# A change to a kernel

A Trainium2 kernel in Tile. Each change is traced through the code before it is run; then its result is given, and at the end why.

## The inputs

From the reference program:

~~~python
D_MODEL = 1024
BATCH = 1
SEQ = 512
DEPTH = 2
HEAD_DIM = 64
ROT_DIM = HEAD_DIM // 4
ROPE_THETA = 500000.0
NORM_EPS = 1e-6
D_FF = 2816
MOBA_HEADS = 8
MOBA_BLOCK = 256
MOBA_TOPK = 3
MOBA_Q_CHUNK = 64
MOBA_WIDTH = MOBA_HEADS * HEAD_DIM
GMLP_GROUPS = 8
GMLP_GROUP_DIM = 64
GMLP_CHUNK = 128
GMLP_WIDTH = GMLP_GROUPS * GMLP_GROUP_DIM
EVEN_IN = 3 * MOBA_WIDTH + 2 * GMLP_WIDTH
EVEN_OUT = MOBA_WIDTH + GMLP_WIDTH
DIFF_HEADS = 8
DIFF_QK_DIM = HEAD_DIM
DIFF_V_DIM = 2 * HEAD_DIM
DIFF_QK_WIDTH = DIFF_HEADS * 2 * DIFF_QK_DIM
DIFF_WIDTH = DIFF_HEADS * DIFF_V_DIM
ODD_IN = 2 * DIFF_QK_WIDTH + DIFF_WIDTH
DIFF_Q_BLOCK = 128
N_EVEN = (DEPTH + 1) // 2
N_ODD = DEPTH // 2
kernel_name = 'hybrid_moba_gmlp_diffattn_macaron'
_gather_blocks = jax.vmap(jax.vmap(lambda tab, idx: tab[idx]))
_drawn_inputs = setup_inputs
def setup_inputs(seed: int = 0) -> dict:
    key = jax.random.key(seed)
    ks = iter(jax.random.split(key, 32))
    nrm = lambda shape, scale: jax.random.normal(next(ks), shape, jnp.float32) * scale
    gain = lambda shape: 1.0 + nrm(shape, 0.02)
    return {
        'x': nrm((BATCH, SEQ, D_MODEL), 1.0),
        'ffn_pre_norm': gain((DEPTH, D_MODEL)),
        'ffn_pre_w_gate': nrm((DEPTH, D_MODEL, D_FF), D_MODEL ** -0.5),
        'ffn_pre_w_up': nrm((DEPTH, D_MODEL, D_FF), D_MODEL ** -0.5),
        'ffn_pre_w_down': nrm((DEPTH, D_FF, D_MODEL), D_FF ** -0.5),
        'mix_norm': gain((DEPTH, D_MODEL)),
        'ffn_post_norm': gain((DEPTH, D_MODEL)),
        'ffn_post_w_gate': nrm((DEPTH, D_MODEL, D_FF), D_MODEL ** -0.5),
        'ffn_post_w_up': nrm((DEPTH, D_MODEL, D_FF), D_MODEL ** -0.5),
        'ffn_post_w_down': nrm((DEPTH, D_FF, D_MODEL), D_FF ** -0.5),
        'even_w_in': nrm((N_EVEN, D_MODEL, EVEN_IN), D_MODEL ** -0.5),
        'even_w_out': nrm((N_EVEN, EVEN_OUT, D_MODEL), EVEN_OUT ** -0.5),
        'gmlp_ln_g': gain((N_EVEN, GMLP_GROUPS, GMLP_GROUP_DIM)),
        'gmlp_ln_b': nrm((N_EVEN, GMLP_GROUPS, GMLP_GROUP_DIM), 0.02),
        'gmlp_w_s': nrm((N_EVEN, GMLP_GROUPS, GMLP_CHUNK, GMLP_CHUNK), GMLP_CHUNK ** -0.5),
        'gmlp_b_s': 1.0 + nrm((N_EVEN, GMLP_GROUPS, GMLP_CHUNK), 0.02),
        'odd_w_in': nrm((N_ODD, D_MODEL, ODD_IN), D_MODEL ** -0.5),
        'odd_w_out': nrm((N_ODD, DIFF_WIDTH, D_MODEL), DIFF_WIDTH ** -0.5),
        'diff_lambda_q1': nrm((N_ODD, DIFF_QK_DIM), 0.1),
        'diff_lambda_k1': nrm((N_ODD, DIFF_QK_DIM), 0.1),
        'diff_lambda_q2': nrm((N_ODD, DIFF_QK_DIM), 0.1),
        'diff_lambda_k2': nrm((N_ODD, DIFF_QK_DIM), 0.1),
        'diff_subln_g': gain((N_ODD, DIFF_V_DIM)),
        'final_norm': gain((D_MODEL,)),
    }
def setup_inputs(seed=0):
    import zlib
    import numpy as np
    out = dict(_drawn_inputs(seed))
    spreads = {}
    factors = {'ffn_pre_norm': 4.38,
     'mix_norm': 2.799,
     'ffn_post_norm': 5.684,
     'gmlp_ln_g': 21.991,
     'gmlp_ln_b': 22.312,
     'gmlp_b_s': 6.495,
     'diff_lambda_q2': 2.931,
     'diff_subln_g': 56.296,
     'final_norm': 8.488}
    for name, (base, spread) in spreads.items():
        noise = np.random.default_rng([zlib.crc32(name.encode()), seed]).standard_normal(out[name].shape)
        drawn = base * np.exp(spread * noise) if base else spread * noise
        out[name] = __import__('jax').numpy.asarray(drawn.astype(out[name].dtype))
    for name, factor in factors.items():
        out[name] = (out[name] * factor).astype(out[name].dtype)
    return out
~~~

## The kernel

This version passes the check below. Parts that the changes do not touch are left out, as marked.

~~~python
import math
from contextlib import ExitStack
import numpy as np
import concourse.bass as bass
import concourse.tile as tile
from concourse import mybir
from concourse.masks import make_identity
from concourse._compat import with_exitstack
F32 = mybir.dt.float32
F32R = mybir.dt.float32r
I32 = mybir.dt.int32
AF = mybir.ActivationFunctionType
OP = mybir.AluOpType
AX = mybir.AxisListType
P = 128
T = 512
D = 1024
KT = D // P
TT = T // P
FF = 2816
NF = FF // P
HF = NF // 2
EPS = 1e-6
BIG = 3.0e38
LAMBDA_INIT = 0.8 - 0.6 * math.exp(-0.3 * 1)
@with_exitstack
def trunk_kernel(ctx: ExitStack, tc: tile.TileContext, a, out):
    nc = tc.nc
    const = ctx.enter_context(tc.tile_pool(name="const", bufs=1))
    act = ctx.enter_context(tc.tile_pool(name="act", bufs=1))
    sm = ctx.enter_context(tc.tile_pool(name="sm", bufs=2))
    ps = ctx.enter_context(tc.tile_pool(name="ps", bufs=8, space=bass.MemoryType.PSUM))
    def bank(name):
        return ps.tile([P, 512], F32, name=name, tag="bank")
    BUFS = {"r2": 28, "h": 19, "tmp": 7, "row": 4}
    def t2k(tag, name, dt=F32):
        return act.tile([P, T], dt, name=name, tag=tag, bufs=BUFS[tag])
    def tmp(name, dt=F32):
        return t2k("tmp", name, dt)
    def w4(name, dt=F32):
        return act.tile([P, 2, T], dt, name=name, tag="w4", bufs=14)
    EB = 3
    EV = (2, 4, 5)
    EV0 = (5, 9, 10)
    OD = (3, 4, 6, 7, 9, 10)
    class Item:
        def __init__(self, loads, raw, pre=None, frees=1, free_pre=0, ahead=0, post=None):
            self.loads, self.raw, self.pre, self.frees, self.free_pre = loads, raw, pre, frees, free_pre
            self.ahead, self.post = ahead, post
    class Stream:
        def __init__(self):
            self.slots, self.items, self.pend = [], [], {}
            self.tokens, self.need, self.loaded, self.live = [], [], 0, 0
            self.pres, self.halves, self.cur, self.mids = 0, [], 0, []
            self.raws = 2
            self.rounded, self.moved = [], []
            self.behind = None
        def item(self, it):
            self.items.append(it)
            if not it.loads:
                self.need.append(len(self.tokens))
                return
            at = len(self.tokens) - it.ahead
            self.tokens[at:at] = it.loads
            self.need = [n + len(it.loads) if n > at else n for n in self.need]
            self.need.append(max(self.need[-1:] + [at + len(it.loads)]))
        def add(self, items, fn, dense=False, raws=2, ahead=3):
            first = len(self.items)
            for it in items:
                self.item(it)
            self.slots.append((first, len(self.items), fn, dense, raws, ahead))
        def later(self, n, fn, front=False):
            fns = self.pend.setdefault(self.cur + n, [])
            fns.insert(0 if front else len(fns), fn)
        def load(self, must, may):
            must = self.need[min(must, len(self.items)) - 1] if must else 0
            may = self.need[min(may, len(self.items)) - 1]
            while self.loaded < must or (self.loaded < may and self.live < self.raws):
                self.moved.append(self.tokens[self.loaded]())
                self.loaded += 1
                self.live += 1
        def pre_to(self, n):
            while self.pres < min(n, len(self.items)):
                it = self.items[self.pres]
                self.load(self.pres + 1, self.pres + 1)
                self.pres += 1
                if it.pre:
                    it.pre()
                self.live -= it.free_pre
        def split_to(self, n):
            while len(self.halves) < min(n, len(self.items)):
                i = len(self.halves)
                self.pre_to(i + 1)
                it = self.items[i]
                raw = it.raw()
                hi, lo = w4("w_hi", F32R), w4("w_lo", F32R)
                hi, lo = [t.rearrange("p n t -> p (n t)")[:, :raw.shape[1]] for t in (hi, lo)]
                self.rounded.append(nc.scalar.activation(hi, raw, AF.Copy))
                if self.behind is None:
                    nc.vector.tensor_sub(lo, raw, hi.bitcast(F32))
                else:
                    with tc.issue_after(self.behind.ins):
                        nc.vector.tensor_sub(lo, raw, hi.bitcast(F32))
                    self.behind = None
                self.live -= it.frees
# ... lines 106 to 108 left out
        def run(self):
            for i, (first, end, fn, dense, raws, ahead) in enumerate(self.slots):
                self.raws = raws
                if dense:
# ... lines 113 to 126 left out
        def step(self):
            self.cur += 1
            mids, self.mids = self.mids, []
            for aux in self.pend.pop(self.cur, []) + mids:
                aux()
        def drain(self):
            while self.pend or self.mids:
                self.step()
    st = Stream()
    def chunk(*srcs, mixed=None):
        keep = {}
        def load():
            t = w4("w_raw").rearrange("p n t -> p (n t)")
            o = 0
            if mixed:
                v = t.rearrange("p (e q c) -> p e q c", q=2, c=mixed)
                for q, s in enumerate(srcs):
                    done = nc.sync.dma_start(v[:, :, q], s.rearrange("p (e c) -> p e c", c=mixed))
                keep["raw"] = t
                return done
            for s in srcs:
                done = nc.sync.dma_start(t[:, o:o + s.shape[1]], s)
                o += s.shape[1]
            keep["raw"] = t[:, :o]
            return done
        return Item([load], lambda: keep["raw"])
    def mm3(o, sh, sl, mh, ml, first, last):
        nc.tensor.matmul(o, sh, mh, start=first, stop=False)
        nc.tensor.matmul(o, sh, ml, start=False, stop=False)
        nc.tensor.matmul(o, sl, mh, start=False, stop=last)
    gains = const.tile([P, 7, KT], F32, name="gains")
    nc.scalar.dma_start(gains, a["gains"])
    xs = act.tile([P, KT, T], F32, name="x")
# ... lines 160 to 162 left out
    nc.sync.dma_start(x[0], a["xT"][0])
    for q, s in enumerate(cuts):
        for c in range(2):
            (nc.sync if q + c else nc.scalar).dma_start(first_raws[c][:, s], a["gu0"][0, c][:, s])
# ... lines 167 to 175 left out
    neg_gains = const.tile([P, 7, KT], F32, name="neg_gains")
    nc.vector.tensor_scalar(neg_gains, gains, -1.0, None, op0=OP.mult)
    ident = const.tile([P, P], F32, name="ident")
    make_identity(nc, ident)
    eps1 = const.tile([P, 1], F32, name="eps1")
    nc.vector.memset(eps1, EPS)
    ones1 = const.tile([P, 1], F32, name="ones1")
    nc.vector.memset(ones1, 1.0)
    def rsqrt(dst, src, scale, n, plus=EPS):
        v, y, a, b = [sm.tile([P, n], F32, name=f"rs{i}") if n <= 32 else tmp(f"rs{i}") for i in range(4)]
# ... lines 186 to 196 left out
    class Norm:
        def __init__(self, idx):
            self.idx = idx
            self.hi, self.lo = {}, {}
            self.acc = self.row = None
        def gain(self, k):
            return gains[:, self.idx, k:k + 1]
        def split(self, k):
            g = self.gain(k)
            hi, lo = t2k("r2", "xh", F32R), t2k("r2", "xl", F32R)
            nc.scalar.activation(hi, x[k], AF.Copy, scale=g)
            self.rest_of = nc.vector.scalar_tensor_tensor(lo, x[k], g, hi.bitcast(F32), op0=OP.mult, op1=OP.subtract)
            self.hi[k], self.lo[k] = hi, lo
        def square(self, k):
            new = self.acc is None
            if new:
                self.acc = t2k("row", "acc")
            sq = self.acc if new else tmp("sq")
            nc.scalar.activation(sq, x[k], AF.Square)
            if not new:
                nc.vector.tensor_add(self.acc, self.acc, sq)
        def feed(self, k):
            self.split(k)
            self.square(k)
        def sums(self):
            pc = bank("pc")
            for t in range(TT):
                nc.tensor.matmul(pc[:, t:t + 1], self.acc[:, t * P:(t + 1) * P], ones1, start=True, stop=True)
            self.col = sm.tile([P, TT], F32, name="rcol", bufs=2)
            self.root = rsqrt(self.col, pc[:, :TT], 1.0 / D, TT)
        def spread(self):
            self.row = bcast_row(self.col, "R")
        def finish_soon(self, wait=1, gap=1):
            self.ready = st.cur + wait + gap
            st.later(wait, self.sums)
            st.later(wait + gap, self.spread)
    LO, HI = slice(0, 256), slice(256, 512)
    KLO, KHI = (0, 1, 2, 3), (4, 5, 6, 7)
    ORDER = (0, 4, 1, 5, 2, 6, 3, 7)
    class SevenNorm(Norm):
        def __init__(self, idx):
            super().__init__(idx)
            self.xt, self.rest = {}, {}
        def halves(self, t, src):
            nc.scalar.activation(t[:, 0], src, AF.Copy)
            nc.vector.tensor_sub(t[:, 1], src, t[:, 0].bitcast(F32))
        def whole(self, p):
            k, q = KLO[p], KHI[p]
            for c, i, s in ((1, k, LO), (2, q, LO), (3, q, HI)):
                self.xt[c, p] = (self.hi[i][:, s], self.lo[i][:, s])
# ... lines 247 to 268 left out
        def last_sums(self):
            for p in range(4):
                k = KLO[p]
                t = (self.hi[k][:, HI], self.lo[k][:, HI])
                nc.scalar.activation(t[0], self.rest[p], AF.Copy)
                nc.vector.tensor_sub(t[1], self.rest[p], t[0].bitcast(F32))
                self.xt[4, p] = t
    def bcast_row(col, name, keep_psum=False):
        pr = bank("pr")
        for t in range(TT):
            nc.tensor.transpose(pr[:, t * P:(t + 1) * P], col[:, t:t + 1].to_broadcast([P, P]), ident)
        if keep_psum:
            return pr
        row = t2k("row", name)
        nc.scalar.activation(row, pr, AF.Copy)
        return row
    def split(src, name, tag):
        return split_into(t2k(tag, name + "h", F32R), t2k(tag, name + "l", F32R), src)
    def split_into(hi, lo, src):
        nc.scalar.activation(hi, src, AF.Copy)
        nc.vector.tensor_sub(lo, src, hi.bitcast(F32))
        return hi, lo
    def project(b, w, norm, ks=range(KT)):
        for k in ks:
            s = slice(k * P, (k + 1) * P)
            mm3(b, w[0][:, s], w[1][:, s], norm.hi[k], norm.lo[k], k == 0, k == KT - 1)
    BANK = {1: "A", 6: "A", 7: "A", 4: "A", 2: "B", 5: "D", 3: "D"}
    class Seven:
        def __init__(self, n, order):
            self.n, self.order = n, order
            self.raw, self.bank = {}, {}
        def load(self, name, *quarters):
            def go():
                t = self.raw[name] = w4("w_raw").rearrange("p n t -> p (n t)")[:, :2 * self.n * P]
                for i, q in enumerate(quarters):
                    dst, src = self.source(t, *q)
                    if i == 0:
                        nc.sync.dma_start(dst, src)
                    else:
                        nc.gpsimd.dma_start(dst, src, accum_op=OP.add)
            return go
        def item(self, c):
            r = self.raw
            def raw(n):
                return lambda: r[n]
            def add(dst, other):
                return lambda: nc.vector.tensor_add(r[dst], r[dst], r[other])
            if c == 1:
                return Item([self.load("a11", (0, 0))], raw("a11"), frees=0)
            if c == 2:
                known = self.order > 1
                return Item([] if known else [self.load("a12", (0, 1))], raw("a12"), frees=int(known or self.order == 0))
            if c == 3:
                if self.order == 0:
                    return Item([], raw("z"))
                known = self.order == 1
                return Item([] if known else [self.load("a12", (0, 1))], raw("z"), add("z", "a12"), free_pre=int(known))
            if c == 4:
                return Item([self.load("a22", (1, 1))], raw("a22"))
            if c == 5:
                return Item([self.load("z", (1, 0), (1, 1))], raw("z"), frees=0, ahead=1)
            if c == 6:
                def post():
                    dst, s = self.source(r["z"], 0, 1)
                    nc.gpsimd.dma_start(dst, s, accum_op=OP.add)
                return Item([], raw("z"), add("z", "a11"), frees=0, free_pre=1, post=post if self.order == 0 else None)
            return Item([self.load("c", (0, 0), (1, 0))], raw("c"), ahead=1)
        def slot(self, c):
            name, new = BANK[c], c in (1, 2, 5)
            def fn(w):
                if new:
                    self.bank[name] = bank("p" + name)
                b = self.bank[name]
                go = {"skip_group_check": True}
                for p in range(self.n):
                    t = self.moving(c, p)
                    for j in range(2):
                        o = b[:, j * 256:(j + 1) * 256]
                        s = slice((j * self.n + p) * P, (j * self.n + p + 1) * P)
                        nc.tensor.matmul(o, w[0][:, s], t[0], start=new and p + j == 0, stop=False, **go)
                        nc.tensor.matmul(o, w[0][:, s], t[1], start=False, stop=False, **go)
                        nc.tensor.matmul(o, w[1][:, s], t[0], start=False, stop=p == self.n - 1, **go)
                for n, aux in self.after(c):
                    st.later(n, aux, c == 6)
            return fn
        def add(self, c, raws=7):
            st.add([self.item(c)], self.slot(c), dense=True, raws=raws)
    def pair(ap):
        return ap.rearrange("p (g t) -> p g t", g=2)
    PARTS = ((0, 3), (3, 6), (6, 9), (9, HF))
    def ffn(which, norm, feed):
        gu, wd = a[f"gu{which}"], a[f"wd{which}"]
        plain = 1 if which else 2
        H, G = {}, {}
        spare = {}
        def gu_tile():
            return act.tile([P, 2, T], F32, name="gu", tag="e", bufs=3)
        def h_tile(c=None):
            if c not in (2, 4):
                return t2k("h", "h", F32R)
            if c == 2:
                spare["t"] = w4("h", F32R)
            return spare["t"][:, (2, 4).index(c)]
        def seven(s):
            return s < PARTS[-1][0]
        def product_of(f, s=slice(0, T)):
            g = G[f]
            nc.vector.tensor_mul(g[:, 1, s], g[:, 1, s], g[:, 0, s])
        def last(s):
            return any(s == e - 1 for _, e in PARTS)
        def parts(hi, lo, src):
            nc.scalar.activation(hi, src, AF.Copy)
            nc.vector.tensor_sub(lo, src, hi.bitcast(F32))
        def operand(s, c, src):
            t = h_tile(c if last(s) else None).rearrange("p (n t) -> p n t", n=2)
            parts(t[:, 0], t[:, 1], src)
            H[c, s] = (t[:, 0], t[:, 1])
        def operands(s, cs, src):
            hi, lo = h_tile(), h_tile()
            parts(hi, lo, src)
            for c, t in zip(cs, (LO, HI)):
                H[c, s] = (hi[:, t], lo[:, t])
        def whole_split(f):
            H[f] = split(G[f][:, 1], "h", "h")
        def quarter(s, m, half):
            return G[s + m * HF][:, 1, half]
        sums = {}
        def sums_57(s):
            t = tmp("h57")
            nc.vector.tensor_sub(t[:, LO], quarter(s, 0, LO), quarter(s, 0, HI))
            nc.vector.tensor_sub(t[:, HI], quarter(s, 1, HI), quarter(s, 0, HI))
            operands(s, (5, 7), t)
            sums[s] = t
        def sum_6(s):
            t = tmp("h64")
            nc.vector.scalar_tensor_tensor(t[:, LO], quarter(s, 0, LO), -1.0, sums[s][:, HI],
                                           op0=OP.mult, op1=OP.subtract)
            sums[s] = t
        def sum_4(s):
            t = sums[s]
            nc.vector.scalar_tensor_tensor(t[:, HI], quarter(s, 1, LO), -1.0, t[:, LO],
                                           op0=OP.mult, op1=OP.subtract)
        def first_operands(s):
            operand(s, 1, quarter(s, 0, LO))
            sums_57(s)
        def other_operands(s):
            operands(s, (2, 3), G[s + HF][:, 1])
            sum_6(s)
            sum_4(s)
            operands(s, (6, 4), sums[s])
        def behind_tap(s):
            if which and s == plain:
                with tc.issue_after(steps[s + 1].tap.ins):
                    other_operands(s)
            else:
                other_operands(s)
        class Up(Seven):
            def __init__(self, s):
                super().__init__(4, int(last(s)))
                self.s, self.seven = s, seven(s)
                self.late = last(s) and seven(s)
                self.v = {}
            def source(self, t, m, half):
                return (t.rearrange("p (g c) -> p g c", g=2),
                        gu[self.s + m * HF].rearrange("g p c -> p g c")[:, :, half * T:(half + 1) * T])
            def moving(self, c, p):
                return norm.xt[c, p]
            def after(self, c):
                s = self.s
                if c in (1, 6):
                    return [(1, lambda: self.copied(c))]
                if c == 2:
                    return [(1, self.c11)]
                if c == 7:
                    return [(1, self.c22)]
                if c == 3:
                    if self.late:
                        return [(1, self.c12), (2, lambda: sums_57(s)), (3, self.sixth)]
                    if last(s):
                        return [(1, self.c12), (2, lambda: product_of(s)), (2, lambda: whole_split(s))]
                    return [(1, self.c12), (2, lambda: product_of(s))] + (
                        [(2, lambda: first_operands(s)), (3, lambda: behind_tap(s))] if self.seven
                        else [(3, lambda: whole_split(s))])
                if c == 4:
                    if self.late:
                        return [(1, self.c21), (2, lambda: product_of(s + HF, LO)), (3, self.second),
                                (4, lambda: operand(s, 4, sums[s][:, HI]))]
                    if last(s):
                        return [(1, self.c21), (1, lambda: product_of(s + HF)), (1, lambda: whole_split(s + HF))]
                    return [(1, self.c21), (2, lambda: product_of(s + HF))] + (
                        [] if self.seven else [(3, lambda: whole_split(s + HF))])
                return []
            def copied(self, c):
                v = tmp("v")
                self.tap = nc.scalar.activation(v, self.bank["A"], AF.Copy, scale=-1.0 if c == 7 else 1.0)
                self.v[c] = pair(v)
            def row(self, s):
                return norm.row[:, None, s].to_broadcast([P, 2, s.stop - s.start])
            def c11(self):
                g = G[self.s] = gu_tile()
                nc.vector.tensor_add(g[:, :, LO], self.v[1], pair(self.bank["B"]))
                if self.late:
                    nc.vector.tensor_mul(g[:, :, LO], g[:, :, LO], self.row(LO))
                    self.quarter_done(0, LO)
                    st.later(1, lambda: operand(self.s, 1, quarter(self.s, 0, LO)))
            def quarter_done(self, m, s):
                g = G[self.s + m * HF]
                nc.scalar.activation(g[:, 0, s], g[:, 0, s], AF.Silu)
                product_of(self.s + m * HF, s)
            def c22(self):
                self.copied(7)
                t = G[self.s + HF] = gu_tile()
                g = t[:, :, HI]
                nc.vector.tensor_sub(g, self.v[7], pair(self.bank["D"]))
                nc.vector.tensor_mul(g, g, self.row(HI))
                if self.late:
                    self.quarter_done(1, HI)
                    st.later(1, lambda: operand(self.s, 3, quarter(self.s, 1, HI)))
            def c12(self):
                g = G[self.s]
                nc.vector.tensor_add(g[:, :, HI], self.v[6], pair(self.bank["D"]))
                if self.late:
                    nc.vector.tensor_mul(g[:, :, HI], g[:, :, HI], self.row(HI))
                    self.quarter_done(0, HI)
                else:
                    nc.vector.tensor_mul(g, g, norm.row[:, None].to_broadcast([P, 2, T]))
                    nc.scalar.activation(g[:, 0], g[:, 0], AF.Silu)
            def c21(self):
                g = G[self.s + HF]
                nc.vector.scalar_tensor_tensor(g[:, :, LO], pair(self.bank["A"]), -1.0,
                                               self.row(LO), op0=OP.mult, op1=OP.mult)
                s = LO if self.late else slice(0, T)
                nc.scalar.activation(g[:, 0, s], g[:, 0, s], AF.Silu)
            def sixth(self):
                sum_6(self.s)
                operand(self.s, 6, sums[self.s][:, LO])
            def second(self):
                operand(self.s, 2, quarter(self.s, 1, LO))
                sum_4(self.s)
        class Down(Seven):
            def __init__(self, d, s0, s1):
                super().__init__(s1 - s0, 2)
                self.d, self.s0, self.cols = d, s0, slice(s0 * P, s1 * P)
            def source(self, t, m, half):
                d = self.d + 2 * m
                return (t.rearrange("p (d c) -> p d c", d=2),
                        wd[half, d:d + 2].rearrange("d p c -> p d c")[:, :, self.cols])
            def moving(self, c, p):
                return H[c, self.s0 + p]
            def after(self, c):
                m, half, sign = {1: (0, LO, 1), 2: (0, LO, 1), 5: (1, HI, -1), 6: (0, HI, 1),
                                 7: (1, HI, -1), 3: (0, HI, 1), 4: (1, LO, -1)}[c]
                def go():
                    o = xs[:, self.d + 2 * m:self.d + 2 * m + 2, half]
                    nc.vector.scalar_tensor_tensor(o, pair(self.bank[BANK[c]]), 0.5 * sign, o,
                                                   op0=OP.mult, op1=OP.add)
                return [(1, go)]
        def down(ds, s0, s1):
            n = s1 - s0
            late = (s1 - 1, s1 - 1 + HF)
            def fn(*ws):
                py = {}
                order = [s for s in range(s0, s1)] + [s + HF for s in range(s0, s1)]
                runs = [order] if len(ds) == 1 else [[f for f in order if f not in late], list(late)]
                for r, fs in enumerate(runs):
                    for d, w in zip(ds, ws):
                        if r == 0:
                            py[d] = bank("py")
                        for f in fs:
                            i = (f - s0) if f < HF else n + f - HF - s0
                            s = slice(i * P, (i + 1) * P)
                            mm3(py[d], w[0][:, s], w[1][:, s], *H[f], r == 0 and f == fs[0],
                                r == len(runs) - 1 and f == fs[-1])
                        if r == len(runs) - 1:
                            nc.vector.scalar_tensor_tensor(x[d], py[d], 0.5, x[d], op0=OP.mult, op1=OP.add)
                            feed(d)
                            if which == 2 and d == ORDER[-1]:
                                st.behind = norms[4].rest_of
            return fn
        def down_halves(ds, s0, s1, root):
            n = s1 - s0
            order = [s for s in range(s0, s1)] + [s + HF for s in range(s0, s1)]
            def fn(*ws):
# ... lines 552 to 554 left out
                for t in (LO, HI):
                    for j, d in enumerate(ds):
                        w = ws[j // 2]
                        for f in order:
# ... lines 559 to 562 left out
                            nc.tensor.matmul(py[d][:, t], w[0][:, s], hi[:, t],
                                             start=t == LO and f == order[0], stop=False, **go)
                            nc.tensor.matmul(py[d][:, t], w[0][:, s], lo[:, t], start=False, stop=False, **go)
                            nc.tensor.matmul(py[d][:, t], w[1][:, s], hi[:, t], start=False,
# ... lines 567 to 571 left out
        def product(f, pg, pu):
            t = G[f] = gu_tile()
            g, u = t[:, 0], t[:, 1]
            nc.vector.tensor_mul(g, pg, norm.row)
            nc.scalar.activation(g, g, AF.Silu)
            nc.vector.tensor_mul(u, pu, norm.row)
            nc.vector.tensor_mul(u, u, g)
            if f >= HF:
                st.later(1, lambda: first_operands(f - HF))
                st.later(2, lambda: other_operands(f - HF))
        banks = {}
        def x_sums(p):
            if which > 0:
                return norm.sums_for(p)
            with tc.issue_after((st.rounded[p // 2 + 1] if p < 3 else norm.root).ins):
                norm.sums_for(p)
        def squares(n):
            with tc.issue_after(st.rounded[n].ins):
                for k in range(4 * n, 4 * n + 4):
                    norm.square(k)
        def first(wg, wu):
            if which == 0:
                squares(0)
                st.later(1, lambda: squares(1))
                norm.finish_soon(4, 1)
            else:
# ... lines 598 to 612 left out
            for p in range(4):
                norm.whole(p)
            st.later(wait, lambda: product(0, pg, pu))
            for p in range(4):
                st.later(p + (2 if which == 0 and p == 3 else 1), lambda p=p: x_sums(p))
        def gate(f):
            def fn(w):
                banks[f] = bank("pg")
                project(banks[f], w, norm)
            return fn
        def up(f):
            def fn(w):
                b = bank("pu")
                project(b, w, norm)
                st.later(max(1, norm.ready - st.cur), lambda: product(f, banks[f], b))
                if f == HF + plain - 1:
                    st.later(4 if which else 2, norm.last_sums)
            return fn
        def add(items, fn, raws=7, dense=1, ahead=3):
            st.add(items, fn, dense=dense, raws=raws, ahead=ahead)
# ... lines 633 to 643 left out
        for s0, s1 in PARTS:
            for s in range(max(s0, plain), s1):
                for c in (5, 6, 2, 7, 1, 3, 4) if last(s) else (5, 6, 2, 7, 1, 4, 3):
                    if c == 1:
                        if s + 1 < HF and (s == plain or s > s0):
                            steps[s + 1].add(1)
                    elif c == 2 and which and s == plain:
                        continue
                    elif s == plain or s > s0 or c in (3, 4):
# ... lines 653 to 660 left out
            if which < 3:
                for ds in [ORDER[:2]] + [(d,) for d in ORDER[2:]]:
                    add([chunk(wd[0, d][:, cols], wd[1, d][:, cols]) for d in ds], down(ds, s0, s1), 5,
                        ahead=2 if which == 2 and ds == ORDER[-1:] else 3)
                continue
            add([chunk(wd[0, d][:, cols], wd[1, d][:, cols]) for d in ORDER[:2]], down(ORDER[:2], s0, s1), 5)
            add([chunk(*[wd[m, d][:, cols] for d in ORDER[i:i + 2] for m in range(2)]) for i in (2, 4, 6)],
                down_halves(ORDER[2:], s0, s1, lambda g: nc.scalar.activation(warm1[:1], g, AF.Sqrt, scale=0.0, bias=eps1[:1])), 5)
    def out_proj(w, halves, hi, lo, norm):
        py = {}
        def mul(d, ws, ks):
            for k in ks:
                s = slice(((d % 2) * 4 + k % 4) * P, ((d % 2) * 4 + k % 4 + 1) * P)
                mm3(py[d], ws[0][:, s], ws[1][:, s], hi[k], lo[k],
                    k == halves[0][0], k == halves[1][-1])
        def done(d):
            nc.vector.tensor_add(x[d], py[d], x[d])
            norm.split(d)
            if d < 4:
                st.later(2, lambda: norm.square(d))
            else:
                norm.square(d)
        def begin(p):
            def fn(ws):
                for d in (2 * p, 2 * p + 1):
                    py[d] = bank("py")
                    mul(d, ws, halves[0])
            return fn
        def end(p):
            def fn(ws):
                for d in (2 * p, 2 * p + 1):
                    mul(d, ws, halves[1])
                    done(d)
            return fn
        def end_early(wa, wb):
            done_ks = {d: [] for d in range(4)}
            for k in halves[1]:
                for d in range(4):
                    if k in hi:
                        mul(d, (wa, wb)[d // 2], [k])
                        done_ks[d].append(k)
                st.step()
            st.drain()
            for d in range(4):
                mul(d, (wa, wb)[d // 2], [k for k in halves[1] if k not in done_ks[d]])
                done(d)
        st.add([chunk(w[0, 0])], begin(0))
# ... lines 708 to 710 left out
        st.add([chunk(w[2, 1])], end(2), raws=4)
        st.add([chunk(w[3, 0])], begin(3), raws=4)
        st.add([chunk(w[3, 1])], end(3), raws=5)
    mask = const.tile([P, 512], F32, name="mask")
# ... lines 715 to 717 left out
    SWAP = list(range(8, 16)) + list(range(8)) + list(range(16, 32))
    def rope_tables(norm):
        both = []
        for n in range(2):
            t = t2k("row", "rope")
            nc.sync.dma_start(t, a["rope"][:, n])
            nc.gpsimd.tensor_mul(t, t, norm.row)
            both.append(t)
        return both
    HALF = (slice(0, 64), slice(64, P))
    def two(name, dt=F32):
        return w4(name, dt)
    def rotated(pq, tables, place, at_once=False):
        cr, sr = tables
        sw, q = tmp("sw"), tmp("q")
        nc.vector.stream_shuffle(sw, pq, SWAP)
        nc.vector.tensor_mul(q, pq, cr)
        nc.vector.tensor_mul(sw, sw, sr)
        nc.vector.tensor_add(q, q, sw)
        if at_once:
            place(q)
        else:
            st.mids.append(lambda: place(q))
    class Pair:
        def __init__(self):
            self.QS, self.KH, self.KL = [], [], []
        def q(self, q):
            for h in range(2):
                own, other = HALF[h], HALF[1 - h]
                t = t2k("r2", "qs", F32R)
                nc.scalar.activation(t[own], q[own], AF.Copy)
                nc.vector.tensor_sub(t[other], q[own], t[own].bitcast(F32))
                self.QS.append(t)
        def k(self, k):
# ... lines 752 to 755 left out
            def move():
                with tc.issue_after(st.moved[-1].ins):
                    nc.sync.dma_start(u[a].bitcast(F32), t[b].bitcast(F32))
                    nc.sync.dma_start(u[b].bitcast(F32), t[b].bitcast(F32))
                nc.gpsimd.dma_start(t[b].bitcast(F32), t[a].bitcast(F32))
            st.later(1, move)
            for w in (t, u):
                self.KH.append(w[:, 0])
                self.KL.append(w[:, 1])
        def scores(self, c, su, o, ebufs):
            nm = sm.tile([P, TT], F32, name="nm")
# ... lines 767 to 780 left out
            all_e = act.tile([P, 10 * P], F32, name="e", tag="e", bufs=ebufs)
# ... lines 782 to 819 left out
    def attend_tokens(v, pt):
        o = bank("o")
        for j in range(TT):
            for i in range(j, TT):
                s = slice(i * P, (i + 1) * P)
                nc.tensor.matmul(o[:, s], pt[j][:, (i - j) * P:(i - j + 1) * P], v[j], start=i == 0,
                                 stop=i == j, skip_group_check=True)
        return o
    def project_tokens(w, norm, begin, evac):
# ... lines 829 to 844 left out
        for c in range(4):
            st.add([chunk(w[c])], part(c))
    def qk_slots(w, norm, tables, pair, hold, after, soon=False):
        def fn(o):
            def go(ws):
                b = bank("pq")
                project(b, ws, norm)
                def evac():
                    rotated(b, tables(), pair.k if o == 0 else pair.q, o == 0 and soon)
                    if o == 1 and hold:
                        st.later(1, after)
                    elif o == 1:
                        after()
                if hold:
                    st.later(hold - o, evac)
                else:
                    evac()
# ... lines 862 to 864 left out
    def even_mixer(norm, then):
# ... lines 866 to 869 left out
        s2 = sm.tile([P, TT, 8], F32, name="ln_s2", bufs=1)
        rs = sm.tile([P, TT, 8], F32, name="ln_rs", bufs=1)
        def begin():
            norm.finish_soon(2)
            st.later(4, lambda: box.update(rope=rope_tables(norm)))
            for c in range(2):
                ws = tmp("ws")
# ... lines 877 to 883 left out
            ln = sm.tile([P, 2, 4], F32, name="ln", bufs=1)
# ... lines 885 to 887 left out
            bs = act.tile([P, T], F32, name="bs", tag="e", bufs=EB)
# ... lines 889 to 892 left out
            def biases():
                for c in range(2):
                    b = bank("prow")
                    nc.tensor.matmul(b, one, wsh[c], start=True, stop=False)
                    nc.tensor.matmul(b, one, wsl[c], start=False, stop=True)
                    for i in range(4):
                        m, r = 2 * c + i // 2, slice(i % 2 * 64, i % 2 * 64 + 64)
                        nc.vector.scalar_tensor_tensor(bs[r, m], b[r, i * P:(i + 1) * P], ln[r, 1, m:m + 1],
                                                       bs[r, m], op0=OP.mult, op1=OP.add)
            st.later(4, biases)
        def by_group(g):
            return g.rearrange("p (g d) -> p g d", d=64)
        def evac_gate(b):
            gv = [two("gv") for _ in range(2)]
            for t in range(TT):
                g = gv[t // 2][:, t % 2]
                nc.scalar.activation(g, b[t], AF.Gelu_apprx_tanh, scale=norm.col[:, t:t + 1])
                cen[t] = g
            for t in range(TT):
                st.later(1 + t // 2, lambda t=t: center(t))
                st.later(4 + t // 2, lambda t=t: finish_gate(t))
            st.later(3, lambda: rsqrt(rs.rearrange("p t g -> p (t g)"), s2.rearrange("p t g -> p (t g)"),
                                      1.0 / 64, TT * 8))
        def center(t):
            g = cen[t]
            mean = sm.tile([P, 8], F32, name="ln_m")
            nc.vector.tensor_reduce(mean, by_group(g), axis=AX.X, op=OP.add)
            nc.vector.tensor_scalar(mean, mean, 1.0 / 64, None, op0=OP.mult)
            nc.vector.tensor_tensor(by_group(g), by_group(g), mean[:, :, None].to_broadcast([P, 8, 64]),
                                    op=OP.subtract)
            sq = tmp("sq")
            nc.scalar.activation(sq, g, AF.Square)
            nc.vector.tensor_reduce(s2[:, t], by_group(sq), axis=AX.X, op=OP.add)
        def finish_gate(t):
            g = cen[t]
            nc.vector.tensor_tensor(by_group(g), by_group(g),
                                    rs[:, t, :, None].to_broadcast([P, 8, 64]), op=OP.mult)
            split_gate(t)
        def split_gate(t):
            gh[t], gl[t] = split(cen[t], "g", "h")
        def unit(c):
            def fn(ws):
                b = bank("pu")
                project(b, ws, norm)
                if c % 2 == 0:
                    box["u"] = two("u")
                w = box["u"][:, c % 2]
                nc.vector.tensor_mul(w, b, norm.row)
                nc.scalar.activation(w, w, AF.Gelu_apprx_tanh)
                u[c] = w
            return fn
# ... lines 944 to 967 left out
        def begin_values():
            for m in range(4):
                st.later(1 + m, lambda m=m: mix_group(m))
        def evac_values(b):
            vs = [[t2k("h", "vs", F32 if t == TT - 1 else F32R).rearrange("p (h n d) -> p h n d", h=4, n=2)
# ... lines 973 to 975 left out
            for t in range(TT):
                c = norm.col[:, t:t + 1]
                for i, v in enumerate(vs[t]):
                    p = b[t][:, i * 256:(i + 1) * 256].rearrange("p (h d) -> p h d", h=4)
                    nc.scalar.activation(v[:, :, 0], p, AF.Copy, scale=c)
# ... lines 981 to 985 left out
        def attend_half(h, pt):
            o = bank("o")
            for j in range(TT):
                v = box["v"][j][h // 4][:, h % 4].rearrange("p n d -> p (n d)")
                for i, part in enumerate(pt[j] if j < TT - 1 else pt[j][:1]):
                    nc.tensor.matmul(o[:, j * P:], v, part, start=j + i == 0, stop=j == TT - 1)
            return o
        def head(p, pair, h):
            keep = {}
            def s():
                keep["su"] = sm.tile([P, TT], F32, name="su")
                keep["e"] = pair.scores(h, keep["su"], 0, EB)
                su = keep["su"]
                nc.vector.reciprocal(su, su)
                for i, e in enumerate(keep["e"]):
                    if i == TT - 1:
                        nc.vector.tensor_scalar(e, e, su[:, i:i + 1], None, op0=OP.mult)
                    else:
                        nc.scalar.activation(e, e, AF.Copy, scale=su[:, i:i + 1])
            def t():
                keep["pt"] = transposed(keep["e"])
            def o():
                o_ = attend_half(2 * p + h, keep["pt"])
                rest = tmp("orest")
                nc.scalar.activation(rest[:64], o_[64:], AF.Copy)
                if h == 0:
                    box["o", p] = tmp("osum")
                r = slice(h * 64, h * 64 + 64)
                nc.vector.tensor_add(box["o", p][r], o_[:64], rest[:64])
                if h == 1:
                    mh[p], ml[p] = split(box["o", p], "m", "h")
            for n, fn in zip(EV0 if p == 0 else EV, (s, t, o)):
                st.later(n + h, fn)
        def pair_slots(p):
            pair = Pair()
            qk_slots(a["eqk"][p], norm, lambda: box["rope"], pair, 0,
                     lambda: [head(p, pair, h) for h in range(2)], p > 0)
# ... lines 1023 to 1030 left out
    def odd_mixer(norm, then):
        mh, ml = {}, {}
        box = {}
        def begin():
            norm.finish_soon()
            st.later(2, lambda: box.update(rope=rope_tables(norm)))
            lv = tmp("lv")[:, :256].rearrange("p (n d) -> p n d", d=64)
            nc.sync.dma_start(lv, a["lam"])
            lp = tmp("lp")[:, :128].rearrange("p (n d) -> p n d", d=64)
            nc.vector.tensor_mul(lp, lv[:, 0:2], lv[:, 2:4])
            ld = sm.tile([P, 2], F32, name="ld", bufs=1)
            nc.vector.tensor_reduce(ld, lp, axis=AX.X, op=OP.add)
            nc.scalar.activation(ld, ld, AF.Exp)
            neg_lam = sm.tile([P, 1], F32, name="neg_lam", bufs=1)
            nc.vector.tensor_sub(neg_lam, ld[:, 1:2], ld[:, 0:1])
            nc.vector.tensor_scalar(neg_lam, neg_lam, -LAMBDA_INIT, None, op0=OP.add)
            sg = sm.tile([P, 1], F32, name="sg", bufs=1)
# ... lines 1048 to 1050 left out
            box["eps"] = sm.tile([P, TT, 8], F32, name="ln_s2", bufs=1)
        def head(h, pair):
            keep = {}
            def s0():
                keep["su"] = sm.tile([P, 2 * TT], F32, name="su2")
                keep["e0"] = pair.scores(0, keep["su"], 0, EB)
            def s1():
                su = keep["su"]
                e0, e1 = keep["e0"], pair.scores(1, su, TT, EB)
                ratio = sm.tile([P, TT], F32, name="su")
                nc.vector.reciprocal(ratio, su[:, TT:])
                nc.vector.scalar_tensor_tensor(ratio, ratio, box["neg_lam"], su[:, :TT], op0=OP.mult, op1=OP.mult)
                for i in range(TT):
                    nc.vector.scalar_tensor_tensor(e0[i], e1[i], ratio[:, i:i + 1], e0[i],
                                                   op0=OP.mult, op1=OP.add)
                nc.vector.scalar_tensor_tensor(box["eps"][:, :, h], su[:, :TT], EPS, su[:, :TT], op0=OP.mult, op1=OP.mult)
            def t():
                keep["pt"] = transposed(keep["e0"], True)
            def o():
                o_ = attend_tokens([v[:, (h % 4) * P:(h % 4 + 1) * P] for v in box["v", h // 4]], keep["pt"])
                keep["o"] = t2k("r2", "o")
                nc.scalar.activation(keep["o"], o_, AF.Copy)
                sq = tmp("sq")
                nc.scalar.activation(sq, o_, AF.Square)
                keep["sq"] = sq
            def c():
                ss = sm.tile([P, TT], F32, name="oss")
                nc.vector.tensor_reduce(ss, keep["sq"].rearrange("p (t d) -> p t d", d=P), axis=AX.X, op=OP.add)
                col = sm.tile([P, TT], F32, name="ocol")
                rsqrt(col, ss, 1.0 / P, TT, box["eps"][:, :, h])
                o_ = keep["o"].rearrange("p (t d) -> p t d", d=P)
                nc.vector.tensor_tensor(o_, o_, col[:, :, None].to_broadcast([P, TT, P]), op=OP.mult)
# ... lines 1083 to 1095 left out
            for n, fn in zip(OD, (s0, s1, t, o, c, r)):
                st.later(n + int(fn is r and h < 7), fn)
        def values_of_four(q):
            b = []
            def part(c):
                def fn(w):
                    if c == 0:
                        b.extend(bank("pv") for _ in range(TT))
                    for k in (2 * c, 2 * c + 1):
                        s = slice(k % 2 * 512, k % 2 * 512 + 512)
                        for t in range(TT):
                            r = slice(t * P, (t + 1) * P)
                            mm3(b[t], norm.hi[k][:, r], norm.lo[k][:, r], w[0][:, s], w[1][:, s],
                                k == 0, k == KT - 1)
                    if c == 3:
                        evac()
                return fn
            def evac():
                box["v", q] = [t2k("h", "v") for _ in range(TT)]
                for t, v in enumerate(box["v", q]):
                    nc.scalar.activation(v, b[t], AF.Copy, scale=norm.col[:, t:t + 1])
            for c in range(4):
# ... lines 1118 to 1142 left out
    twice = const.tile([P, KT], F32, name="twice")
    nc.vector.tensor_scalar(twice, gains[:, last.idx], 2.0, None, op0=OP.mult)
    def scaled(k, s):
        nc.scalar.activation(x[k][:, s], x[k][:, s], AF.Copy, scale=twice[:, k:k + 1])
    def last_feed(k, s=slice(0, T)):
        n = s.stop - s.start
        go = {"skip_group_check": True}
        sq = tmp("sq")[:, :n]
        if k not in ends:
            if last.acc is None:
                last.acc = t2k("row", "acc")
# ... lines 1154 to 1171 left out
        r, v, y, both = [sm.tile([P, n // P], F32, name=f"rs{i}") for i in range(4)]
# ... lines 1173 to 1213 left out
    st.loaded = st.pres = 2
    st.moved = [None, None]
    st.halves += parts
    st.run()
def _stationary(w):
    n = w.shape[1] // P
    return w.reshape(KT, P, n, P).transpose(2, 1, 0, 3).reshape(n, P, KT * P)
def _two(w0, w1):
    return np.stack([_stationary(w0), _stationary(w1)], 1)
def _moving(w):
    return w.reshape(4, 2, P, 512).transpose(0, 2, 1, 3).reshape(4, P, 1024)
def _pairs(w):
    return w.reshape(2, 4, P, 4, 256).transpose(3, 0, 2, 1, 4).reshape(4, 2, P, 1024)
def _out(w, order):
    v = w.reshape(2, 4, P, 4, 2, P).transpose(3, 0, 2, 4, 1, 5).reshape(4, 2, P, 1024)
    return v[:, order]
def _down(w):
    return w.reshape(2, HF, P, KT, P).transpose(0, 3, 2, 1, 4).reshape(2, KT, P, HF * P)
def _rope():
    f32 = np.float32
    inv = (f32(1.0) / (f32(500000.0) ** (np.arange(0, 16, 2, dtype=f32) / f32(16)))).astype(f32)
    ang = (np.arange(T, dtype=f32)[:, None] * inv[None, :]).astype(f32)
    c, s = np.cos(ang).astype(f32).T, np.sin(ang).astype(f32).T
    cos, sin = np.ones((P, T), f32), np.zeros((P, T), f32)
    for h in (0, 64):
        cos[h:h + 8], cos[h + 8:h + 16] = c, c
        sin[h:h + 8], sin[h + 8:h + 16] = -s, s
    return np.stack([cos, sin], 1)
def kernel(**inputs):
# ... lines 1243 to 1271 left out
    for name, v in a.items():
        v = np.ascontiguousarray(v)
        arrays[f"in_{name}"] = v
        aps[name] = nc.dram_tensor(f"in_{name}", v.shape, mybir.dt.from_np(v.dtype), kind="ExternalInput").ap()
    out = nc.dram_tensor("out", (KT, P, T), F32, kind="ExternalOutput").ap()
# ... lines 1277 to 1282 left out
~~~

## The check

Each version is built for the chip and then run in the instruction-level simulator with its race detector on. The run must end, and the outputs must be finite and agree with the reference within bounds. A version can fail by a data race, a semaphore race, a deadlock, NaN or inf, wrong values, a read of memory that it has not written, or a refusal by the build. The simulator fills memory that was never written with NaN and refuses most reads of bytes that still belong to an earlier tile. Tile gives a tile its slot at its first write; tiles of one tag take their slots in the order in which the code first writes them, while other ready work may be reordered; a deadlock over slots is found when the kernel is built.

## Change 1, to the kernel above

~~~diff
--- before.py
+++ after.py
@@ -296,7 +296,7 @@
     class Seven:
         def __init__(self, n, order):
             self.n, self.order = n, order
-            self.raw, self.bank = {}, {}
+            self.raw, self.bank, self.allocs = {}, {}, []
         def load(self, name, *quarters):
             def go():
                 t = self.raw[name] = w4("w_raw").rearrange("p n t -> p (n t)")[:, :2 * self.n * P]
@@ -348,8 +348,8 @@
                         nc.tensor.matmul(o, w[0][:, s], t[0], start=new and p + j == 0, stop=False, **go)
                         nc.tensor.matmul(o, w[0][:, s], t[1], start=False, stop=False, **go)
                         nc.tensor.matmul(o, w[1][:, s], t[0], start=False, stop=p == self.n - 1, **go)
-                for n, aux in self.after(c):
-                    st.later(n, aux, c == 6)
+                for i, (n, aux) in enumerate(self.after(c)):
+                    st.later(n, aux, i == 0 and aux not in self.allocs)
             return fn
         def add(self, c, raws=7):
             st.add([self.item(c)], self.slot(c), dense=True, raws=raws)
@@ -428,6 +428,7 @@
                 self.s, self.seven = s, seven(s)
                 self.late = last(s) and seven(s)
                 self.v = {}
+                self.allocs = [self.c11, self.c22]
             def source(self, t, m, half):
                 return (t.rearrange("p (g c) -> p g c", g=2),
                         gu[self.s + m * HF].rearrange("g p c -> p g c")[:, :, half * T:(half + 1) * T])
@@ -440,7 +441,7 @@
                 if c == 2:
                     return [(1, self.c11)]
                 if c == 7:
-                    return [(1, self.c22)]
+                    return [(1, lambda: self.copied(c)), (1, self.c22)]
                 if c == 3:
                     if self.late:
                         return [(1, self.c12), (2, lambda: sums_57(s)), (3, self.sixth)]
@@ -476,7 +477,6 @@
                 nc.scalar.activation(g[:, 0, s], g[:, 0, s], AF.Silu)
                 product_of(self.s + m * HF, s)
             def c22(self):
-                self.copied(7)
                 t = G[self.s + HF] = gu_tile()
                 g = t[:, :, HI]
                 nc.vector.tensor_sub(g, self.v[7], pair(self.bank["D"]))
~~~

### Trace

1. Hunks in order.
 - `Seven.__init__` gains a Python list `allocs`.
 - `Seven.slot` replaces the front flag `c == 6` by `i == 0 and aux not in self.allocs`. This touches only the order inside `st.pend`.
 - `Up.__init__` sets `self.allocs = [self.c11, self.c22]`.
 - `Up.after(7)` lists `copied(7)` and then `c22`.
 - `c22` drops its own `self.copied(7)`. Tags concerned: `tmp` (7 slots), `e` (3), PSUM banks A and D.

2. Does `aux not in self.allocs` work on bound methods? Each `self.c11` access makes a new object, but bound methods compare equal on the same instance and function. Lambdas compare unequal. `Up` calls `super().__init__` first, so its list survives; `Down` keeps `[]`. The flag is therefore true for `copied(1)`, `copied(6)`, `copied(7)`, `c12`, `c21` and every `Down` `go`, and false for `c11` and `c22`.

3. Does anything change step? `later` still receives the same n, so each function stays between the same two slots and only the order within a step moves. `c22` reads bank D after slot 5 and must precede slot 3, which adds to D. It is still at slot 7 + 1, while slots run 7, 1', 4, 3 or 7, 1', 3, 4. `copied(7)` reads A before slot 4 adds to it, as before. The body of `run` is left out, but both versions use it alike.

4. Who writes `self.v[7]` before `c22` reads it? `copied(7)` is inserted at index 0 and `c22` appended to the same list, so the copy always runs first. The scale test `c == 7` holds because the lambda closes over the argument of `after`. The operands are unchanged: ScalarE reads PSUM and writes SBUF.

5. A normal s, counting its slot 5 as 0: slots 5,6,2,7,1',4,3 are 0..6. `copied(6)` is at 2, `c11` at 3, `copied(7)` and `c22` at 4, `copied(1)'` at 5, `c21` at 6. At 7 stand `product_of(s+HF)` from slot 4 and `c12` from slot 3. `c12` now goes first. It writes `G[s]`; the product uses `G[s+HF]`, finished by `c21` at 6. They are disjoint.

6. A late s (2, 5, 8): slot 3 is 5, slot 4 is 6. Step 7 holds `sums_57(s)` and `c21`, now with `c21` first. Could it overwrite an input? `c21` writes `G[s+HF]` columns LO; `sums_57` reads `quarter(s, 1, HI)` and both halves of `G[s]`. Different bytes. At 5, `copied(1)'` passes `operand(s, 3, ...)`: tag `tmp` against tag `h`, no shared data.

7. The last s = 10: slot 3 leaves `product_of(s)` and `whole_split(s)` at 7. Slot 4 puts `c21` in front and appends `product_of(s+HF)` and `whole_split(s+HF)` behind. The Silu still comes before its product.

8. `Down`: each `go` runs first in its step but after its slot's matmuls, and allocates nothing. Each updates one xs quarter, and two updates of a quarter come from different slots in the old order. The code adding these slots is partly left out.

9. Slots of tag `e`: `c11` and `c22` keep their places relative to all appended functions, including `other_operands` and `second`, which release G. No releaser moves behind an allocation.

10. Slots of tag `tmp`: can an earlier `copied` need an eighth? The tight place is the start of an ffn with `which` above 0. `last_sums` is 4 steps after `up(HF)`; if slots 5, 6, 7 follow directly, `copied(7)` lands in the same step and now goes first. If `rest` holds four `tmp` tiles (`sums_for` is left out), the count is 4 + v6 + v7 = 6, or 7 if v1 is unread. h57 and h64 have their readers in earlier steps. For a late s, v1', v6', v7', h57 and h64 make 5. The printed lines show no eighth.

11. `behind_tap` takes `steps[s + 1].tap` at slot 3 + 3, where `copied(6)` of s+1 was already put in front. Its edge target stays the same. No `issue_after` edge names a later instruction, and Tile derives the semaphores from the new order.

12. Weighing: the riskiest new access is `c22` reading `self.v[7]` from a separate function; the insert at 0 followed by an append closes it. The remaining doubt is `tmp` pressure through left-out lines, which would show as a build deadlock. The forecast is that it passes.

Verdict before the run: it passes the check (chance of passing: 88 in 100).

### Result

The version passed the check. It also gave the right result on a Trainium2 chip.

## Why change 1 passed

A near version read memory that it had not written, or went out of bounds:

~~~text
RuntimeError: Attempt to read data for sbuf tensor gu_3865 (id: 514) accessed memory that's potentially conflicting with
  - gu_3373 (line 365, id: 460)
~~~

From that version to this one:

~~~diff
--- before.py
+++ after.py
@@ -349,6 +349,6 @@
                         nc.tensor.matmul(o, w[0][:, s], t[1], start=False, stop=False, **go)
                         nc.tensor.matmul(o, w[1][:, s], t[0], start=False, stop=p == self.n - 1, **go)
-                for n, aux in self.after(c):
-                    st.later(n, aux, n == 1 and aux not in self.allocs)
+                for i, (n, aux) in enumerate(self.after(c)):
+                    st.later(n, aux, i == 0 and aux not in self.allocs)
             return fn
         def add(self, c, raws=7):
~~~

The change could most easily have broken at the last s = 10 (`last(s)` true, `seven(s)` false). There `after(4)` returns three entries for one step: `(1, self.c21)`, `(1, lambda: product_of(s + HF))`, `(1, lambda: whole_split(s + HF))`. `later` with front set does `fns.insert(0, ...)`, so three front inserts would run in reverse. `i == 0` puts only `c21` in front and appends the other two, so the order stays write, product, split.

The near version used `n == 1`, true for all three, and gave `whole_split`, `product_of`, `c21`. At that point `c22` has written only `g = t[:, :, HI]`; `whole_split` reads all of `G[f][:, 1]`, whose LO half `c21` has yet to write. Those bytes likely still belong to an earlier `gu` tile, which fits the message: `gu_3865` against `gu_3373`. The message names the tiles but not the reading instruction. In every printed list the first entry has n = 1, so the two conditions differ only for this list; at `c22` neither inserts in front: here `i == 0` is already false, and in the near version `self.allocs` blocks it.

The rule, that most reads of bytes still held by an earlier tile are refused, comes from the check. The chip run reported for this version was right.

The trace in hindsight. Step 7 decided it: it put `c21` in front with the product and split appended behind, though it did not state the reversal that several front inserts would cause.

Its number is false: "`whole_split(s)` at 7". For s = 10 the test `s + 1 < HF` is 11 < 11, so no slot 1' is added. Slots 5,6,2,7,3,4 are 0..5, and both `whole_split(s)` and `c21` fall at 6. Step 3's "7, 1', 4, 3 or 7, 1', 3, 4" omits that same case, 7, 3, 4. Neither alters the order found.

Step 10 rested on the left-out `sums_for` and on assumed slot spacing. The pass settles its doubt about a `tmp` deadlock. Steps 3 and 8 also leaned on left-out lines, and the pass bears them out.

To carry over. When a change widens which deferred functions are inserted at index 0, look for a list whose entries share one step, and check that at most its first goes in front, since several front inserts run in reverse and can put a reader before its writer.
